# A change to a kernel

A Trainium2 kernel in Tile for eight cores. Each change is traced through the code before it is run; then its result is given, and at the end why.

## The inputs

From the reference program:

~~~python
D_MODEL = 1024
BATCH = 1
SEQ = 2048
DEPTH = 1
D_MIX = D_MODEL
D_RG = D_MIX // 2
D_ML = D_MIX - D_RG
RG_BLOCKS = 8
RG_BLOCK_DIM = D_RG // RG_BLOCKS
RG_C = 8.0
ML_HEADS = 4
ML_HEAD_DIM = D_ML // ML_HEADS
ML_CHUNK = 64
CONV_WIDTH = 4
D_FF = 4 * D_MODEL
EPS = 1e-6
SPLIT_SIZES = (D_RG, D_RG, D_ML, D_ML, D_ML, D_ML, ML_HEADS, ML_HEADS)
D_IN = sum(SPLIT_SIZES)
kernel_name = "hymba_rglru_mlstm_sandwich_layer"
_drawn_inputs = setup_float32
def setup_float32(seed: int = 0) -> dict:
    key = jax.random.key(0)
    ks = jax.random.split(key, 24)
    f32 = jnp.float32
    nrm = lambda k, shape, scale: jax.random.normal(k, shape, f32) * scale
    gain = lambda k, shape: 1.0 + 0.02 * jax.random.normal(k, shape, f32)
    u = jax.random.uniform(ks[9], (DEPTH, D_RG), f32, 0.9, 0.999)
    p = u ** (1.0 / RG_C)
    rg_lambda = jnp.log(p) - jnp.log1p(-p)
    ml_fgate_b = jnp.linspace(3.0, 6.0, ML_HEADS, dtype=f32)[None, :] + nrm(ks[13], (DEPTH, ML_HEADS), 0.1)
    return {
        "x": jax.random.normal(ks[0], (BATCH, SEQ, D_MODEL), f32),
        "pre_mix_gain": gain(ks[1], (DEPTH, D_MODEL)),
        "w_in": nrm(ks[2], (DEPTH, D_MODEL, D_IN), D_MODEL ** -0.5),
        "rg_conv_w": nrm(ks[3], (DEPTH, CONV_WIDTH, D_RG), CONV_WIDTH ** -0.5),
        "rg_conv_b": nrm(ks[4], (DEPTH, D_RG), 0.02),
        "rg_gate_r_w": nrm(ks[5], (DEPTH, RG_BLOCKS, RG_BLOCK_DIM, RG_BLOCK_DIM), RG_BLOCK_DIM ** -0.5),
        "rg_gate_r_b": nrm(ks[6], (DEPTH, D_RG), 0.02),
        "rg_gate_i_w": nrm(ks[7], (DEPTH, RG_BLOCKS, RG_BLOCK_DIM, RG_BLOCK_DIM), RG_BLOCK_DIM ** -0.5),
        "rg_gate_i_b": nrm(ks[8], (DEPTH, D_RG), 0.02),
        "rg_lambda": rg_lambda,
        "ml_conv_w": nrm(ks[10], (DEPTH, CONV_WIDTH, 2 * D_ML), CONV_WIDTH ** -0.5),
        "ml_conv_b": nrm(ks[11], (DEPTH, 2 * D_ML), 0.02),
        "ml_igate_b": nrm(ks[12], (DEPTH, ML_HEADS), 0.1),
        "ml_fgate_b": ml_fgate_b,
        "rg_out_gain": gain(ks[14], (DEPTH, D_RG)),
        "ml_out_gain": gain(ks[15], (DEPTH, D_ML)),
        "w_out": nrm(ks[16], (DEPTH, D_MIX, D_MODEL), D_MIX ** -0.5),
        "post_mix_gain": gain(ks[17], (DEPTH, D_MODEL)),
        "pre_mlp_gain": gain(ks[18], (DEPTH, D_MODEL)),
        "mlp_w_up": nrm(ks[19], (DEPTH, D_MODEL, D_FF), D_MODEL ** -0.5),
        "mlp_w_down": nrm(ks[20], (DEPTH, D_FF, D_MODEL), D_FF ** -0.5),
        "post_mlp_gain": gain(ks[21], (DEPTH, D_MODEL)),
    }
def setup_float32(seed=0):
    import zlib
    import numpy as np
    out = dict(_drawn_inputs(seed))
    spreads = {}
    factors = {'rg_gate_r_b': 8.0,
     'rg_gate_i_b': 8.0,
     'ml_conv_b': 6.159,
     'ml_igate_b': 200.0,
     'rg_out_gain': 94.843,
     'ml_out_gain': 83.651,
     'post_mix_gain': 10.297,
     'pre_mlp_gain': 41.835,
     'post_mlp_gain': 55.589}
    for name, (base, spread) in spreads.items():
        noise = np.random.default_rng([zlib.crc32(name.encode()), seed]).standard_normal(out[name].shape)
        drawn = base * np.exp(spread * noise) if base else spread * noise
        out[name] = __import__('jax').numpy.asarray(drawn.astype(out[name].dtype))
    for name, factor in factors.items():
        out[name] = (out[name] * factor).astype(out[name].dtype)
    return out
def setup_inputs():
    return {k: jnp.asarray(v).astype(jnp.bfloat16) for k, v in setup_float32(0).items()}
~~~

## The kernel

This version passes the check below. Parts that the changes do not touch are left out, as marked.

~~~python
from contextlib import ExitStack
import concourse.tile as tile
import concourse.bass as bass
from concourse import mybir
from concourse.replica_groups import get_cc_xor_peer_info
F32 = mybir.dt.float32
BF = mybir.dt.bfloat16
AF = mybir.ActivationFunctionType
OP = mybir.AluOpType
AX = mybir.AxisListType
NCORE = 8
T = 256
D = 1024
KT = 8
HALO = 3
TH = T + HALO
GROUP = [list(range(8))]
BIG = 1.0e30
LN_EPS = 1e-6
NW = 10
def input_shard_spec():
    return {}
def kernel(tc, ins, outs):
# ... lines 24 to 36 left out
    ):
        mx_guard = ExitStack()
        mx = mx_guard.enter_context(tc.sbuf_pool(name="mx", bufs=1))
        def pj(shape=(128, 512), dtype=F32, name="pj"):
            return ps.tile(list(shape), dtype, name=name, tag="pj", bufs=6)
        def tp(shape, dtype, name="tp"):
            return ps.tile(list(shape), dtype, name=name, tag="tp", bufs=2)
        def after(inst, *earlier):
            for e in earlier:
                tc.add_manual_dep(
                    inst.ins, e.ins.name,
                    mybir.DependencyInfo(mybir.DependencyClass.Sync, mybir.DependencyReason.DATA),
                    reason="paced load")
        V, S, G_, PE = nc.vector, nc.scalar, nc.gpsimd, nc.tensor
        h1 = apool.tile([128, 2, D], BF, name="h1")
        warm = h1[:, 0, 0:512]
        V.memset(warm, 0.0)
        sce = mx.tile([4, 8, 2], F32, name="sce")
        call = mx.tile([128, 8, 516], BF, name="call")
        ste = mx.tile([8, 8, 128], F32, name="ste")
# ... lines 57 to 60 left out
        def gather(dst, src, sem):
            return cc.remote_dma_broadcast_einops(dst, src, remote_sem=sem, repeat="R p f -> S p R f")
        xt = apool.tile([128, 2, D], BF, name="xt")
        xh = apool.tile([24, 128], BF, name="xh")
# ... lines 65 to 71 left out
        w_up = ins["mlp_w_up"][0].rearrange("(k p) f -> p k f", p=128)
        w_dn = ins["mlp_w_down"][0].rearrange("(k p) d -> p k d", p=128)
        loads = []
        def load8(name, src, k, *deps):
            t = wpool.tile([128, 4096], BF, name=name, tag="w8k", bufs=NW)
            v = t[:].rearrange("p (k e) -> p k e", k=k)
            d = nc.sync.dma_start(out=v, in_=src)
            after(d, *loads[-2:-1], *deps)
            loads.append(d)
            return v
        def load_win(name, c0):
            return load8(name, w_in[:, :, c0:c0 + 512], KT)
        gbc = {}
        for nm in ("pre_mix_gain", "post_mix_gain", "pre_mlp_gain", "post_mlp_gain"):
            gbc[nm] = cpool.tile([128, D], BF, name="g_" + nm)
        mog = cpool.tile([128, 512], BF, name="mog")
        S.dma_start(out=gbc["pre_mix_gain"][:], in_=ins["pre_mix_gain"][0:1, :].to_broadcast([128, D]))
        wif8 = wpool.tile([128, KT, 8], BF, name="wif8")
        nc.sync.dma_start(out=wif8[:], in_=w_in[:, :, 3072:3080])
        w_rx = load_win("w_rx", 0)
        prm = [cpool.tile([64, 128], BF, name="prm0"), cpool.tile([32, 128], BF, name="prm1")]
        V.memset(prm[0][:], 0.0)
        V.memset(prm[1][:], 0.0)
        gw = cpool.tile([128, 4, 2, 128], BF, name="gw")
# ... lines 96 to 98 left out
        def prow(key, src, eng, part):
            n = src.shape[0]
            r = fill[part]
            eng.dma_start(out=prm[part][r:r + n, :], in_=src)
            rows[key] = r + 64 * part
            fill[part] += n
        prow("rcw", ins["rg_conv_w"][0].rearrange("w (t c) -> (w t) c", c=128), S, 0)
        prow("mcw", ins["ml_conv_w"][0].rearrange("w (t c) -> (w t) c", c=128), S, 0)
        eps0 = cpool.tile([128, 1], F32, name="eps0")
        V.memset(eps0[:], 1.0)
        tch = cpool.tile([128, 1], F32, name="tch")
        S.activation(tch[:], eps0[:], AF.Sqrt)
        prow("mcb", ins["ml_conv_b"][0].rearrange("(t c) -> t c", c=128), S, 1)
        prow("lam", ins["rg_lambda"][0].rearrange("(t c) -> t c", c=128), S, 1)
        ident = cpool.tile([128, 128], BF, name="ident")
        G_.memset(ident[:], 0.0)
        G_.affine_select(out=ident[:], in_=ident[:], pattern=[[-1, 128]], compare_op=OP.not_equal,
                         fill=1.0, base=0, channel_multiplier=1)
        blk = cpool.tile([24, 3, 8], F32, name="blk")
        G_.memset(blk[:], 1.0)
        G_.affine_select(out=blk[:], in_=blk[:], pattern=[[-8, 3], [0, 8]], compare_op=OP.is_ge,
                         fill=0.0, base=0, channel_multiplier=1)
        G_.affine_select(out=blk[:], in_=blk[:], pattern=[[8, 3], [0, 8]], compare_op=OP.is_ge,
                         fill=0.0, base=7, channel_multiplier=-1)
        prow("gain", ins["pre_mix_gain"][0].rearrange("(k c) -> k c", c=128), G_, 0)
        prow("rcb", ins["rg_conv_b"][0].rearrange("(t c) -> t c", c=128), G_, 0)
        ifb_b = cpool.tile([36, 1], BF, name="ifb_b")
        G_.dma_start(out=ifb_b[32:36, :], in_=ins["ml_fgate_b"][0].rearrange("(h o) -> h o", o=1))
        prow("rbr", ins["rg_gate_r_b"][0].rearrange("(t c) -> t c", c=128), G_, 1)
        prow("rbi", ins["rg_gate_i_b"][0].rearrange("(t c) -> t c", c=128), G_, 1)
        gwd = []
        for gi, nm in enumerate(("rg_gate_r_w", "rg_gate_i_w")):
            src = ins[nm][0].rearrange("(t two) i j -> two i t j", two=2)
            for half in range(2):
                gwd.append(G_.dma_start(
                    out=gw[half * 64:(half + 1) * 64, :, gi, half * 64:(half + 1) * 64], in_=src[half]))
        prow("rog", ins["rg_out_gain"][0].rearrange("(t c) -> t c", c=128), G_, 1)
        G_.dma_start(out=ifb_b[0:4, :], in_=ins["ml_igate_b"][0].rearrange("(h o) -> h o", o=1))
        w_k = load8("w_k", w_in[:, :, 1536:2048], KT, gwd[3])
        w_v = load_win("w_v", 2048)
        w_q = load_win("w_q", 1024)
        w_rg = load_win("w_rg", 512)
        w_o = load_win("w_o", 2560)
        tab = cpool.tile([128, 16], F32, name="tab")
        V.memset(tab[:, 0:8], 1.0)
        V.memset(tab[:, 8:16], 0.0)
        pm = cpool.tile([128, 8], F32, name="pm")
        V.tensor_copy(pm[:], tab[:, bass.ds(8 - pid_dve, 8)])
        mhalf = cpool.tile([128, 4], F32, name="mhalf")
        V.memset(mhalf[:], -0.5)
        epsd = cpool.tile([128, 1], F32, name="epsd")
        V.memset(epsd[:], LN_EPS)
        onepe = cpool.tile([128, 1], F32, name="onepe")
        V.memset(onepe[:], 0.25 * (1.0 + 2.0 ** -23))
        wif = wpool.tile([128, KT, 36], BF, name="wif")
        V.memset(wif[:], 0.0)
        junk = apool.tile([128, D], BF, name="junk")
        pwm = pj((128, 512), F32, "pwm")
        def heat(n):
            for i in range(n):
                PE.matmul(pwm[:], lhsT=h1[:, 0, 0:128], rhs=warm, start=True, stop=True)
        heat(10)
        def rstd_of(ss, n, name):
            p, f = ss.shape
            t = wk.tile([p, f], F32, name=name + "_l")
            S.activation(t[:], ss, AF.Sqrt, bias=epsd[:p, :], scale=1.0 / n)
            o = wk.tile([p, f], F32, name=name)
            V.reciprocal(o[:], t[:])
            return o
        uT = mx.tile([128, KT, TH], BF, name="uT")
        cp = cpool.tile([128, 96], F32, name="cp")
        cpb = cpool.tile([128, 64], BF, name="cpb")
        pp0 = tp((128, 64), BF, "pp0")
        PE.transpose(pp0[:], prm[0][:], ident[:64, :64])
        def P(key, i):
            c = rows[key] + i
            return cp[:, c:c + 1]
        def P4(key, n=4):
            return cp[:, rows[key]:rows[key] + n]
        ssqs, ssh = [wk.tile([128, 1], F32, name="ssq") for b in range(2)], wk.tile([24, 1], F32, name="ssh")
        rsl = [wk.tile([128, 1], F32, name="rsl") for b in range(2)]
        rshl = wk.tile([24, 1], F32, name="rshl")
        psh = pj((24, 1), F32, "psh")
        xgs = [wk.tile([128, D], BF, name="xg", tag="xg") for b in range(2)]
        pts = [tp((128, KT, 128), BF, "pt") for b in range(2)]
        sl = [slice(HALO + b * 128, HALO + (b + 1) * 128) for b in range(2)]
        def x_sq(b):
            S.activation(junk[:], xt[:, b, :], AF.Square, accum_out=ssqs[b][:])
            S.activation(rsl[b][:], ssqs[b][:], AF.Sqrt, bias=epsd[:], scale=1.0 / D)
        def x_gain(b):
            V.tensor_tensor(xgs[b][:], xt[:, b, :], gbc["pre_mix_gain"][:], OP.mult)
        def x_scale(b):
            V.reciprocal(rsl[b][:], rsl[b][:])
            V.tensor_scalar(xgs[b][:], xgs[b][:], rsl[b][:], None, OP.mult)
            for k in range(KT):
                PE.transpose(pts[b][:, k, :], xgs[b][:, k * 128:(k + 1) * 128], ident[:])
# ... lines 195 to 215 left out
        xgh = wk.tile([24, 128], BF, name="xgh")
# ... lines 217 to 219 left out
        ifb = cpool.tile([36, 1], F32, name="ifb")
        nfb = cpool.tile([36, 1], F32, name="nfb")
        V.tensor_scalar(nfb[32:36, :], ifb_b[32:36, :], -1.0, None, OP.mult)
        def dgt(tag, name):
            return mx.tile([128, 16, 128], BF, name=name, tag=tag, bufs=1)
        def diag(eng, out, col0, nt, lo, hi):
            wv = cpb[:, col0:col0 + 4 * nt].rearrange("p (w t) -> p t w", w=4)
            for t in range(lo, hi):
                eng.tensor_tensor(out[:, 4 * (t % 4):4 * (t % 4) + 4, :], ident[:].unsqueeze(1).to_broadcast([128, 4, 128]),
                                  wv[:, t, :].unsqueeze(2).to_broadcast([128, 4, 128]), OP.mult)
# ... lines 230 to 232 left out
        nbr = cpool.tile([128, 4], F32, name="nbr")
        nbi = cpool.tile([128, 4], F32, name="nbi")
        hcb = cpool.tile([128, 8], F32, name="hcb")
        n8 = cpool.tile([128, 4], F32, name="n8")
        n8x = cpool.tile([128, 4], F32, name="n8x")
        def params_b():
# ... lines 239 to 243 left out
            ll = wk.tile([128, 4], F32, name="ll")
# ... lines 245 to 257 left out
        identf = cpool.tile([128, 128], F32, name="identf")
        G_.tensor_copy(identf[:], ident[:])
        sp = mx.tile([4, T], F32, name="sp")
        S.activation(sp[:], pif[32:36, :], AF.Softplus, bias=nfb[32:36, :], scale=-1.0)
        bigm = cpool.tile([128, 128], BF, name="bigm")
        G_.memset(bigm[:], 0.0)
        G_.affine_select(out=bigm[:], in_=bigm[:], pattern=[[1, 128]], compare_op=OP.is_ge,
                         fill=BIG, base=0, channel_multiplier=-1)
        dm = cpool.tile([4, 4, 9], F32, name="dm")
        G_.memset(dm[:], 0.0)
        G_.affine_select(out=dm[:], in_=dm[:], pattern=[[-1, 4], [0, 9]], compare_op=OP.not_equal,
                         fill=1.0, base=0, channel_multiplier=1)
        ones4 = cpool.tile([4, 128], F32, name="ones4")
        G_.memset(ones4[:], 1.0)
        vau = mx.tile([128, 2, 4, 129], BF, name="vau")
        G_.memset(vau[:, :, :, 128:129], 1.0)
        sel = cpool.tile([68, 4, 128], BF, name="sel")
# ... lines 275 to 278 left out
        G3 = mx.tile([68, T], BF, name="G3")
        G_.memset(G3[:], 0.0)
        onesb = cpool.tile([128, 128], BF, name="onesb")
        G_.memset(onesb[:], 1.0)
        diag(G_, dgk, rows["mcw"], 8, 4, 8)
        Fn = mx.tile([4, T], F32, name="Fn")
        gg = mx.tile([4, T], F32, name="gg")
        Gl = mx.tile([4, T], F32, name="Gl")
        sc = mx.tile([4, 2], F32, name="sc")
        ngm = mx.tile([4, 1], F32, name="ngm")
        kwr = sp
        def gates_a():
            V.tensor_tensor_scan(Fn[:], sp[:], sp[:], 0.0, OP.add, OP.max)
            V.scalar_tensor_tensor(gg[:], pif[0:4, :], ifb[0:4, :], Fn[:], OP.add, OP.add)
        def gates_b():
            V.tensor_tensor_scan(Gl[:], gg[:], gg[:], -3.0e38, OP.max, OP.max)
            V.tensor_scalar(sc[:, 0:1], Fn[:, T - 1:T], -1.0, None, OP.mult)
            scd = V.tensor_copy(sc[:, 1:2], Gl[:, T - 1:T])
            V.tensor_scalar(ngm[:], sc[:, 1:2], -1.0, None, OP.mult)
            inc = gather(sce[:], sc[:], s0)
            cc.wait_inc(s0, inc, acquire=[sce[:]])
            return scd
        def mm_ch(w, t, name="pc"):
            p = pj((128, TH), F32, name)
            for k in range(KT):
                PE.matmul(p[:], lhsT=w[:, k, t * 128:(t + 1) * 128], rhs=uT[:, k, :],
                          start=(k == 0), stop=(k == KT - 1))
            return p
        def evac(p, eng):
            u = wk.tile([128, TH], BF, name="cu", bufs=3)
            if eng is S:
                S.copy(u[:], p[:])
            else:
                eng.tensor_copy(u[:], p[:])
            return u
        def dconv(u, t, dg):
            y = pj((128, T), F32, "py")
            for w_ in range(4):
                PE.matmul(y[:], lhsT=dg[:, 4 * t + w_, :], rhs=u[:, w_:w_ + T], start=(w_ == 0), stop=(w_ == 3))
            return y
        kT = mx.tile([128, 4, T], BF, name="kT")
        qT = mx.tile([128, 4, T], BF, name="qT")
        st = mx.tile([128, 4, 2], F32, name="st")
        aa = mx.tile([128, 4, T], F32, name="aa")
        ix = mx.tile([128, 4, T], F32, name="ix")
        a2 = mx.tile([128, 4, T], F32, name="a2")
        rsum = mx.tile([128, 4], F32, name="rsum")
        def rg_post(t, y):
            xc = wk.tile([128, T], BF, name="xc", tag="t512", bufs=4)
            S.activation(xc[:], y[:], AF.Identity, bias=P("rcb", t))
            return xc
        def rg_gate_mm(t, xc):
            p = pj((128, 2, T), F32, "pg")
            for g in range(2):
                PE.matmul(p[:, g, :], lhsT=gw[:, t, g, :], rhs=xc[:], start=True, stop=True)
            return p
        def rg_gate_post(t, p, xc):
            er = wk.tile([128, T], F32, name="er", tag="t1k", bufs=4)
            S.activation(er[:], p[:, 0, :], AF.Tanh, bias=nbr[:, t:t + 1], scale=0.5, accum_out=rsum[:, t:t + 1])
            ei = wk.tile([128, T], F32, name="ei", tag="t1k", bufs=4)
            S.activation(ei[:], p[:, 1, :], AF.Tanh, bias=nbi[:, t:t + 1], scale=0.5)
            S.activation(aa[:, t, :], er[:], AF.Exp, bias=n8[:, t:t + 1], scale=n8[:, t:t + 1])
            G_.tensor_tensor(a2[:, t, :], aa[:, t, :], aa[:, t, :], OP.mult)
            V.scalar_tensor_tensor(ix[:, t, :], ei[:], 1.0, xc[:], OP.add, OP.mult)
        def rg_sqrt(t2):
            s2_ = slice(2 * t2, 2 * t2 + 2)
            S.activation(a2[:, s2_, :], a2[:, s2_, :], AF.Sqrt, bias=onepe[:], scale=-0.25)
            for t in range(2 * t2, 2 * t2 + 2):
                G_.tensor_tensor(ix[:, t, :], ix[:, t, :], a2[:, t, :], OP.mult)
        def rg_scan(t2):
            for t in range(2 * t2, 2 * t2 + 2):
                V.tensor_tensor_scan(a2[:, t, :], aa[:, t, :], ix[:, t, :], 0.0, OP.mult, OP.add)
        def qk_conv(u, t, dg, b0):
            y = pj((128, T), F32, "py")
            for w_ in range(4):
                PE.matmul(y[:], lhsT=dg[:, 4 * t + w_, :], rhs=u[:, w_:w_ + T], start=(w_ == 0), stop=(w_ == 3))
            return y, hcb[:, b0 + t:b0 + t + 1]
        def silu(dst, t, y):
            py, bias = y
            yb = wk.tile([128, T], BF, name="yb", tag="t512", bufs=4)
            S.activation(yb[:], py[:], AF.Identity, bias=bias)
            e = wk.tile([128, T], F32, name="e", tag="t1k", bufs=4)
            S.activation(e[:], yb[:], AF.Tanh)
            V.scalar_tensor_tensor(dst[:, t, :], e[:], 1.0, yb[:], OP.add, OP.mult)
# ... lines 363 to 369 left out
        p2 = mm_ch(w_rx, 2)
        u2 = evac(p2, V)
        gates_a()
        y1 = dconv(u1, 1, dgr)
# ... lines 374 to 387 left out
        x3 = rg_post(3, y3)
        g2 = rg_gate_mm(2, x2)
        rg_gate_post(2, g2, x2)
        S.activation(kwr[:], gg[:], AF.Exp, bias=ngm[:])
        pk1 = mm_ch(w_k, 1)
        uk1 = evac(pk1, V)
# ... lines 394 to 398 left out
        V.tensor_tensor(rsum[:], rsum[:], n8[:], OP.mult)
        V.tensor_tensor(rsum[:], rsum[:], n8x[:], OP.add)
        S.activation(st[:, :, 0], rsum[:], AF.Exp)
        pk2 = mm_ch(w_k, 2)
        uk2 = evac(pk2, V)
        yk1 = qk_conv(uk1, 1, dgk, 4)
        silu(kT, 1, yk1)
        ptk = tp((128, 4, 4), F32, "ptk")
        for b in range(2):
            PE.transpose(ptk[:, b, :], kwr[:, b * 128:(b + 1) * 128], identf[:4, :4])
            PE.transpose(ptk[:, 2 + b, :], gg[:, b * 128:(b + 1) * 128], identf[:4, :4])
        gt = mx.tile([128, 4, 4], F32, name="gt")
        V.tensor_copy(gt[:], ptk[:])
        def gtok(b, h):
            return gt[:, 2 + b, h:h + 1]
        Fm = mx.tile([4, 8], F32, name="Fm")
        V.tensor_tensor(Fm[:], sce[:, :, 0], pm[:4, :], OP.mult)
        cum = mx.tile([4, 8], F32, name="cum")
        V.tensor_tensor_scan(cum[:], ones4[:, :8], Fm[:], 0.0, OP.mult, OP.add)
        pk3 = mm_ch(w_k, 3)
        uk3 = evac(pk3, V)
        yk2 = qk_conv(uk2, 2, dgk, 4)
        silu(kT, 2, yk2)
        Dm = mx.tile([4, 8], F32, name="Dm")
        V.tensor_tensor(Dm[:], Fm[:], cum[:], OP.subtract)
        V.tensor_scalar(Dm[:], Dm[:], cum[:, 7:8], None, OP.add)
        tm = mx.tile([4, 8], F32, name="tm")
        V.tensor_tensor(tm[:], Dm[:], sce[:, :, 1], OP.add)
        mb = mx.tile([4, 8], F32, name="mb")
        V.tensor_scalar(mb[:], pm[:4, :], -1.0, BIG, OP.add, OP.mult)
        V.tensor_tensor(tm[:], tm[:], mb[:], OP.add)
        wr = mx.tile([4, 9], F32, name="wr")
        mi = wr[:, 8:9]
        mx8 = mx.tile([4, 1], F32, name="mx8")
        V.tensor_reduce(mx8[:], tm[:], AX.X, OP.max)
        V.tensor_tensor(mi, mx8[:], cum[:, 7:8], OP.max)
        nmi = mx.tile([4, 1], F32, name="nmi")
        V.tensor_scalar(nmi[:], mi, -1.0, None, OP.mult)
        G = mx.tile([4, T], F32, name="G")
        gr = mx.tile([4, T], F32, name="gr")
        V.tensor_scalar(G[:], Gl[:], mi, None, OP.max)
        def mm_tok(w, b):
            p = pj()
            for k in range(KT):
                PE.matmul(p[:], lhsT=uT[:, k, HALO + b * 128:HALO + (b + 1) * 128], rhs=w[:, k, :],
                          start=(k == 0), stop=(k == KT - 1))
            return p
        qs = mx.tile([128, 4, T], BF, name="qs")
        SP = [mx.tile([128, 384], BF, name="SP%d" % h) for h in range(4)]
        def att_g(h):
            pG = pj((128, T), F32, "pG")
            PE.matmul(pG[:], lhsT=sel[:, h, :], rhs=G3[:], start=True, stop=True)
            return pG
        def att_s(h):
            pS = pj((128, 384), F32, "pS")
            PE.matmul(pS[:, 0:T], lhsT=kT[:, h, 0:128], rhs=qT[:, h, :], start=True, stop=True)
            PE.matmul(pS[:, T:384], lhsT=kT[:, h, 128:T], rhs=qT[:, h, 128:T], start=True, stop=True)
            return pS
        def att_p(h, pG):
            w1 = wk.tile([128, T], BF, name="w1", tag="t512", bufs=4)
            arg = wk.tile([128, 384], F32, name="arg")
            ar3 = arg[:].rearrange("p (a s) -> p a s", a=3)[:, 0:3:2, :]
            V.scalar_tensor_tensor(arg[:, 0:128], pG[:, 0:128], gtok(0, h), bigm[:], OP.subtract, OP.add)
            V.scalar_tensor_tensor(arg[:, 256:384], pG[:, 128:256], gtok(1, h), bigm[:], OP.subtract, OP.add)
            S.activation(w1[:], pG[:], AF.Exp, bias=wB[:, h, 8:9], scale=-1.0)
            S.activation(arg[:, 128:256], pG[:, 128:256], AF.Exp, bias=gtok(0, h), scale=-1.0)
            S.activation(ar3, ar3, AF.Exp, scale=-1.0)
            return w1, arg
        def att_f(h, pS, w1, arg):
            V.tensor_tensor(SP[h][:], pS[:], arg[:], OP.mult)
            G_.tensor_tensor(qs[:, h, :], qT[:, h, :], w1[:], OP.mult)
        gel = mx.tile([128, 4, T], BF, name="gel")
        so = mx.tile([128, 2, 512], BF, name="so")
        def gate_mm(t2):
            p = pj((128, 2, T), F32, "pgt")
            for i in range(2):
                t = 2 * t2 + i
                for k in range(KT):
                    PE.matmul(p[:, i, :], lhsT=w_rg[:, k, t * 128:(t + 1) * 128], rhs=uT[:, k, HALO:],
                              start=(k == 0), stop=(k == KT - 1))
            return p
        def dg_c(h):
            G_.tensor_tensor(dgC[h // 2][:, (h % 2) * 8:(h % 2) * 8 + 8, :],
                             ident[:].unsqueeze(1).to_broadcast([128, 8, 128]),
                             wB[:, h, 0:8].unsqueeze(2).to_broadcast([128, 8, 128]), OP.mult)
        def o_gate(b):
            po = mm_tok(w_o, b)
            S.activation(so[:, b, :], po[:], AF.Tanh, scale=0.5)
            G_.tensor_scalar(so[:, b, :], so[:, b, :], 0.5, 0.5, OP.mult, OP.add)
# ... lines 488 to 490 left out
        S.activation(wr[:, 0:8], tm[:], AF.Exp, bias=nmi[:])
        S.copy(vau[:, 0, :, 0:128], pv0[:].rearrange("p (h e) -> p h e", h=4))
        pv1 = mm_tok(w_v, 1)
        S.copy(vau[:, 1, :, 0:128], pv1[:].rearrange("p (h e) -> p h e", h=4))
        wx = mx.tile([4, 4, 9], F32, name="wx")
        V.tensor_tensor(wx[:], dm[:], wr[:].unsqueeze(1).to_broadcast([4, 4, 9]), OP.mult)
        rg_sqrt(0)
        rg_sqrt(1)
        kw = mx.tile([128, 2, 4, 128], BF, name="kw")
        for b in range(2):
            pt = tp((128, 4, 128), BF, "ptkk")
            for h in range(4):
                PE.transpose(pt[:, h, :], kT[:, h, b * 128:(b + 1) * 128], ident[:])
            V.tensor_tensor(kw[:, b, :, :], pt[:], gt[:, b, :].unsqueeze(2).to_broadcast([128, 4, 128]), OP.mult)
        pq0 = mm_ch(w_q, 0)
        uq0 = evac(pq0, V)
# ... lines 507 to 509 left out
        V.tensor_tensor(G3[64:68, :], gr[:], G3[32:36, :], OP.subtract)
        pw = tp((128, 36), F32, "pw")
        PE.matmul(pw[:], lhsT=ones4[:], rhs=wx[:].rearrange("p a b -> p (a b)"), start=True, stop=True)
        cloc = mx.tile([128, 4, 129], BF, name="cloc")
        for hp in range(2):
            p = pj((128, 2, 129), F32, "pcl")
            for i in range(2):
                h = hp * 2 + i
                for b in range(2):
                    PE.matmul(p[:, i, :], lhsT=kw[:, b, h, :], rhs=vau[:, b, h, :],
                              start=(b == 0), stop=(b == 1))
            sent = V.tensor_copy(cloc[:, 2 * hp:2 * hp + 2, :], p[:])
        inc = gather(call[:], cloc[:].rearrange("p h e -> p (h e)"), s1)
        cc.wait_inc(s1, inc, acquire=[call[:]])
        wB = mx.tile([128, 4, 9], F32, name="wB")
        V.tensor_copy(wB[:], pw[:].rearrange("p (a b) -> p a b", a=4))
        dgC = [dgt("dg0", "dgC0"), dgt("dg1", "dgC1")]
        wo = [load8("wo%d" % n, w_out[:, :, n * 512:(n + 1) * 512], KT, scd) for n in range(2)]
        for nm in ("post_mix_gain", "pre_mlp_gain", "post_mlp_gain"):
            nc.sync.dma_start(out=gbc[nm][:], in_=ins[nm][0:1, :].to_broadcast([128, D]))
        nc.sync.dma_start(out=mog[:], in_=ins["ml_out_gain"][0:1, :].to_broadcast([128, 512]))
        wup = [load8("wup%d" % j, w_up[:, :, j * 512:(j + 1) * 512], KT) for j in range(2)]
        pq1 = mm_ch(w_q, 1)
        uq1 = evac(pq1, V)
        yq0 = qk_conv(uq0, 0, dgq, 0)
# ... lines 535 to 537 left out
        rg_scan(0)
        dg_c(0)
        pq2 = mm_ch(w_q, 2)
        uq2 = evac(pq2, V)
        yq1 = qk_conv(uq1, 1, dgq, 0)
        pG1 = att_g(1)
        silu(qT, 1, yq1)
        pg0 = gate_mm(0)
        pS0 = att_s(0)
        att_f(0, pS0, *f0)
        f1 = att_p(1, pG1)
        rg_scan(1)
        V.tensor_copy(st[:, :, 1], a2[:, :, T - 1])
        dg_c(1)
        pq3 = mm_ch(w_q, 3)
        uq3 = evac(pq3, V)
        yq2 = qk_conv(uq2, 2, dgq, 0)
        pG2 = att_g(2)
        silu(qT, 2, yq2)
        pst = tp((8, 128), F32, "pst")
        PE.transpose(pst[:], st[:].rearrange("p t s -> p (t s)"), identf[:])
        stt = mx.tile([8, 128], F32, name="stt")
        V.tensor_copy(stt[:], pst[:])
        inc = gather(ste[:], stt[:], s2)
        cc.wait_inc(s2, inc, acquire=[ste[:]])
        pS1 = att_s(1)
        att_f(1, pS1, *f1)
        f2_ = att_p(2, pG2)
        dg_c(2)
        o_gate(0)
        yq3 = qk_conv(uq3, 3, dgq, 0)
        pG3 = att_g(3)
        silu(qT, 3, yq3)
        pS2 = att_s(2)
        att_f(2, pS2, *f2_)
        f3 = att_p(3, pG3)
        dg_c(3)
        ms = Gl
        V.tensor_tensor(ms[:], Fn[:], G[:], OP.subtract)
        fl = Gl
        S.activation(fl[:], ms[:], AF.Exp)
        pg1 = gate_mm(1)
        pS3 = att_s(3)
        att_f(3, pS3, *f3)
        S.activation(gel[:, 0:2, :], pg0[:], AF.Gelu_apprx_tanh)
        S.activation(gel[:, 2:4, :], pg1[:], AF.Gelu_apprx_tanh)
        pfl = tp((128, 2, 4), F32, "pfl")
        for b in range(2):
            PE.transpose(pfl[:, b, :], fl[:, b * 128:(b + 1) * 128], identf[:4, :4])
        flt = mx.tile([128, 2, 4], F32, name="flt")
        V.tensor_scalar(flt[:], pfl[:], float(128 ** 0.5), None, OP.mult)
        psr = tp((128, 8, 8), F32, "psr")
        for c in range(8):
            PE.transpose(psr[:, c, :], ste[:, c, :], identf[:8, :8])
        am = mx.tile([128, 4, 8], F32, name="am")
        hm_ = mx.tile([128, 4, 8], F32, name="hm_")
        psv = psr[:].rearrange("p c (t s) -> p t c s", s=2)
        pmb = pm[:].unsqueeze(1).to_broadcast([128, 4, 8])
        V.tensor_scalar(am[:], psv[:, :, :, 0], -1.0, None, OP.add)
        V.tensor_tensor(hm_[:], psv[:, :, :, 1], pmb, OP.mult)
        V.tensor_tensor(am[:], am[:], pmb, OP.mult)
        V.tensor_scalar(am[:], am[:], 1.0, None, OP.add)
        V.memset(am[:, :, 0:1], 0.0)
        hs = mx.tile([128, 32], F32, name="hs")
        V.tensor_tensor_scan(hs[:], am[:].rearrange("p t c -> p (t c)"), hm_[:].rearrange("p t c -> p (t c)"),
                             0.0, OP.mult, OP.add)
        cin = mx.tile([128, 4, 129], BF, name="cin")
        for hp in range(2):
            p = pj((128, 2, 129), F32, "pci")
            for i in range(2):
                h = hp * 2 + i
                for c in range(8):
                    PE.matmul(p[:, i, :], lhsT=dgC[h // 2][:, (h % 2) * 8 + c, :],
                              rhs=call[:, c, h * 129:(h + 1) * 129], start=(c == 0), stop=(c == 7))
            S.copy(cin[:, 2 * hp:2 * hp + 2, :], p[:])
        yT = apool.tile([128, 8, T], BF, name="yT")
        yg = kw[:].rearrange("p b h e -> p (b h e)").rearrange("p (t s) -> p t s", t=4)
        sqs = []
        for t in range(4):
            V.tensor_tensor_scan(a2[:, t, :], aa[:, t, :], ix[:, t, :], hs[:, t * 8 + 7:t * 8 + 8], OP.mult, OP.add)
            V.tensor_tensor(yg[:, t, :], a2[:, t, :], gel[:, t, :], OP.mult)
            sq = wk.tile([128, T], BF, name="sq", tag="t512", bufs=4)
            S.activation(sq[:], yg[:, t, :], AF.Square)
            S.activation(yT[:, t, :], yg[:, t, :], AF.Identity, scale=P("rog", t))
            sqs.append(sq)
        wup += [load8("wup%d" % j, w_up[:, :, j * 512:(j + 1) * 512], KT, sent) for j in range(2, 8)]
        wdn = [load8("wdn%d" % j, w_dn[:, j * 4:(j + 1) * 4, :], 4) for j in range(8)]
        def rg_norm():
            pss = tp((128, 2), F32, "pss")
            for b in range(2):
                for t in range(4):
                    PE.matmul(pss[:, b:b + 1], lhsT=sqs[t][:, b * 128:(b + 1) * 128], rhs=onesb[:, 0:1],
                              start=(t == 0), stop=(t == 3))
            inv = cpool.tile([128, 2], F32, name="inv")
            epb = cpool.tile([128, 2], F32, name="epb")
            ivn = cpool.tile([128, 2], F32, name="ivn")
            ive = cpool.tile([128, 2], F32, name="ive")
            V.tensor_scalar(inv[:], pss[:], 1.0 / 512, LN_EPS, OP.mult, OP.add)
            V.tensor_scalar(epb[:], inv[:], LN_EPS, None, OP.mult)
            V.reciprocal(inv[:], inv[:])
            V.tensor_scalar(ivn[:], inv[:], 1.0 / 128, None, OP.mult)
            V.tensor_scalar(ive[:], inv[:], LN_EPS, None, OP.mult)
            return inv, epb, ivn, ive
        def ml_mm(b):
            pns = []
            for hp in range(2):
                pn = pj((128, 2, 129), F32, "pn")
                for i in range(2):
                    h = hp * 2 + i
                    offs = [128 * b] + ([256] if b == 1 else [])
                    for jb, off in enumerate(offs):
                        PE.matmul(pn[:, i, :], lhsT=SP[h][:, off:off + 128],
                                  rhs=vau[:, jb, h, :], start=(jb == 0), stop=False)
                    PE.matmul(pn[:, i, :], lhsT=qs[:, h, b * 128:(b + 1) * 128], rhs=cin[:, h, :],
                              start=False, stop=True)
                pns.append(pn)
            return pns
        def ml_post(b, pns):
            den = wk.tile([128, 4], F32, name="den")
            hmt = wk.tile([128, 4, 128], F32, name="hmt")
            nss = wk.tile([128, 4], F32, name="nss")
            for hp in range(2):
                S.activation(den[:, 2 * hp:2 * hp + 2], pns[hp][:, :, 128], AF.Abs)
            V.tensor_tensor(den[:], den[:], flt[:, b, :], OP.max)
            V.reciprocal(den[:], den[:])
            for h in range(4):
                V.scalar_tensor_tensor(hmt[:, h, :], pns[h // 2][:, h % 2, 0:128], den[:, h:h + 1],
                                       so[:, b, h * 128:(h + 1) * 128], OP.mult, OP.mult)
                S.activation(junk[:, 0:128], hmt[:, h, :], AF.Square, accum_out=nss[:, h:h + 1])
            return hmt, nss
        def ml_norm(b, hmt, nss):
            rm = wk.tile([128, 4], F32, name="rm")
            V.tensor_scalar(rm[:], nss[:], ivn[:, b:b + 1], ive[:, b:b + 1], OP.mult, OP.add)
            G_.tensor_tensor(rm[:], rm[:], mhalf[:], OP.pow)
            ym = wk.tile([128, 4, 128], BF, name="ym", tag="b1k")
            for h in range(4):
                V.scalar_tensor_tensor(ym[:, h, :], hmt[:, h, :], rm[:, h:h + 1], mog[:, h * 128:(h + 1) * 128],
                                       OP.mult, OP.mult)
            return ym
        def ml_tr(b, ym):
            pt = tp((128, 4, 128), BF, "pty")
            for h in range(4):
                PE.transpose(pt[:, h, :], ym[:, h, :], ident[:])
            S.copy(yT[:, 4:6, b * 128:(b + 1) * 128], pt[:, 0:2, :])
            V.tensor_copy(yT[:, 6:8, b * 128:(b + 1) * 128], pt[:, 2:4, :])
        vT = apool.tile([128, KT, T], BF, name="vT")
        ep2 = [cpool.tile([128, 1], F32, name="ep2_%d" % b) for b in range(2)]
        pos = {}
        def op_mm(b, half):
            for n in range(2):
                if half == 0:
                    pos[b, n] = pj((128, 512), F32, "po")
                for k in range(4 * half, 4 * half + 4):
                    PE.matmul(pos[b, n][:], lhsT=yT[:, k, b * 128:(b + 1) * 128], rhs=wo[n][:, k, :],
                              start=(k == 0), stop=(k == KT - 1))
        def vnorm(b):
            p2 = [pos[b, 0], pos[b, 1]]
            ss = wk.tile([128, 2], F32, name="ss2")
            for n in range(2):
                S.activation(junk[:, n * 512:(n + 1) * 512], p2[n][:], AF.Square, accum_out=ss[:, n:n + 1])
            s1_ = wk.tile([128, 1], F32, name="s1_")
            V.tensor_tensor(s1_[:], ss[:, 0:1], ss[:, 1:2], OP.add)
            rs = wk.tile([128, 1], F32, name="rs2")
            V.tensor_scalar(rs[:], s1_[:], 1.0 / D, epb[:, b:b + 1], OP.mult, OP.add)
            G_.tensor_tensor(rs[:], rs[:], mhalf[:, 0:1], OP.pow)
            vb = wk.tile([128, D], BF, name="vb", tag="xg")
            for n in range(2):
                c = slice(n * 512, (n + 1) * 512)
                tt = wk.tile([128, 512], BF, name="sandt", tag="b1k")
                V.scalar_tensor_tensor(tt[:], p2[n][:], rs[:], gbc["post_mix_gain"][:, c], OP.mult, OP.mult)
                V.tensor_tensor(h1[:, b, c], tt[:], xt[:, b, c], OP.add)
                V.tensor_tensor(vb[:, c], h1[:, b, c], gbc["pre_mlp_gain"][:, c], OP.mult)
            return vb
        def vtr(b, vb):
            for n in range(2):
                pt = tp((128, 4, 128), BF, "ptv")
                for k in range(4):
                    PE.transpose(pt[:, k, :], vb[:, (4 * n + k) * 128:(4 * n + k + 1) * 128], ident[:])
                S.copy(vT[:, 4 * n:4 * n + 2, b * 128:(b + 1) * 128], pt[:, 0:2, :])
                V.tensor_copy(vT[:, 4 * n + 2:4 * n + 4, b * 128:(b + 1) * 128], pt[:, 2:4, :])
        pn0 = ml_mm(0)
        inv, epb, ivn, ive = rg_norm()
        hm0 = ml_post(0, pn0)
        o_gate(1)
        pn1 = ml_mm(1)
        ym0 = ml_norm(0, *hm0)
        op_mm(0, 0)
        ml_tr(0, ym0)
        hm1 = ml_post(1, pn1)
        op_mm(0, 1)
        ym1 = ml_norm(1, *hm1)
        op_mm(1, 0)
        vb0 = vnorm(0)
        ml_tr(1, ym1)
        op_mm(1, 1)
        vtr(0, vb0)
        cc_guard.close()
        mx_guard.close()
        ml = stack.enter_context(tc.sbuf_pool(name="ml", bufs=1, reuse_waits="tile"))
        ffT = ml.tile([128, 32, T], BF, name="ffT")
        def up(p, f2, lo, hi):
            for i in range(2):
                f = 2 * f2 + i
                for k in range(KT):
                    PE.matmul(p[:, i, lo:hi], lhsT=wup[f // 4][:, k, (f % 4) * 128:(f % 4 + 1) * 128],
                              rhs=vT[:, k, lo:hi], start=(k == 0), stop=(k == KT - 1))
        def relu2(p, f2):
            rl = wk.tile([128, 2, T], BF, name="rl")
            S.activation(rl[:], p[:], AF.Relu)
            V.tensor_tensor(ffT[:, 2 * f2:2 * f2 + 2, :], rl[:], rl[:], OP.mult)
        NA = 4
        pua = [pj((128, 2, T), F32, "pu") for f2 in range(NA)]
        for f2 in range(NA):
            up(pua[f2], f2, 0, 128)
        vb1 = vnorm(1)
        vtr(1, vb1)
        for f2 in range(NA):
            up(pua[f2], f2, 128, T)
            relu2(pua[f2], f2)
        for b in range(2):
            ssq = wk.tile([128, 1], F32, name="ssq3")
            S.activation(junk[:], h1[:, b, :], AF.Square, accum_out=ssq[:])
            V.tensor_scalar(ep2[b][:], ssq[:], 1.0 / D, LN_EPS, OP.mult, OP.add)
            V.tensor_tensor(ep2[b][:], ep2[b][:], ep2[b][:], OP.mult)
            V.tensor_scalar(ep2[b][:], ep2[b][:], LN_EPS, None, OP.mult)
        for f2 in range(NA, 16):
            p = pj((128, 2, T), F32, "pu")
            up(p, f2, 0, T)
            relu2(p, f2)
        ov = out[0].rearrange("(c b p) d -> p c b d", c=8, b=2)
        every = [ml.tile([128, 7, D], BF, name="every%d" % b) for b in range(2)]
        obs = [ml.tile([128, D], BF, name="ob%d" % b) for b in range(2)]
        with tc.collective(replica_groups=GROUP, shared_outs=[every[0][:], every[1][:]], sems=2) as fc:
            fc.wait_entry_barrier(synchronizes=[every[0][:], every[1][:]])
            for b in range(2):
                ob = obs[b]
                ss = wk.tile([128, 2], F32, name="ss2")
                tt = wk.tile([128, D], BF, name="tt", tag="xg")
                ps2 = []
                for n in range(2):
                    c = slice(n * 512, (n + 1) * 512)
                    p = pj()
                    for f in range(32):
                        PE.matmul(p[:], lhsT=ffT[:, f, b * 128:(b + 1) * 128],
                                  rhs=wdn[f // 4][:, f % 4, c], start=(f == 0), stop=(f == 31))
                    S.activation(junk[:, c], p[:], AF.Square, scale=float(D ** -0.5), accum_out=ss[:, n:n + 1])
                    V.tensor_tensor(tt[:, c], p[:], gbc["post_mlp_gain"][:, c], OP.mult)
                    if n == 0:
                        V.tensor_tensor(ss[:, 0:1], ss[:, 0:1], ep2[b][:], OP.add)
                rs = wk.tile([128, 1], F32, name="rs2")
                S.activation(rs[:], ss[:, 1:2], AF.Sqrt, bias=ss[:, 0:1])
                V.reciprocal(rs[:], rs[:])
                for n in range(2):
# ... lines 791 to 807 left out
~~~

## The check

Each version is built for the chip and then run in the instruction-level simulator with its race detector on. The run must end, and the outputs must be finite and agree with the reference within bounds. A version can fail by a data race, a semaphore race, a deadlock, NaN or inf, wrong values, a read of memory that it has not written, or a refusal by the build. The simulator fills memory that was never written with NaN and refuses most reads of bytes that still belong to an earlier tile. Tile gives a tile its slot at its first write; tiles of one tag take their slots in the order in which the code first writes them, while other ready work may be reordered; a deadlock over slots is found when the kernel is built. The race detector takes semaphore waits and drains, with what follows from them, as order. Queue order serves between TensorE's matmuls and transposes, except in the row-tile case below; on another engine it does not order a compute instruction's write after an earlier compute instruction's read, whatever the distance. It also counts as data races, when nothing orders them, two engines on one PSUM bank and 32-partition quadrant, reads included; two matmuls from different row tiles of one tiling mode into one bank and quadrant; and two Pool instructions in which different Q7 cores both read or both write the same 16 partitions, the cores being counted from each operand's start partition. A wait on an engine's compute instruction covers its earlier compute instructions. Most reads of SBUF or PSUM bytes last written under another tensor's name are refused, padding included.

## Change 1, to the kernel above

~~~diff
--- before.py
+++ after.py
@@ -138,6 +138,9 @@
         w_v = load_win("w_v", 2048)
         w_q = load_win("w_q", 1024)
         w_rg = load_win("w_rg", 512)
+        for nm in ("post_mix_gain", "pre_mlp_gain", "post_mlp_gain"):
+            nc.sync.dma_start(out=gbc[nm][:], in_=ins[nm][0:1, :].to_broadcast([128, D]))
+        nc.sync.dma_start(out=mog[:], in_=ins["ml_out_gain"][0:1, :].to_broadcast([128, 512]))
         w_o = load_win("w_o", 2560)
         tab = cpool.tile([128, 16], F32, name="tab")
         V.memset(tab[:, 0:8], 1.0)
@@ -403,6 +406,10 @@
         uk2 = evac(pk2, V)
         yk1 = qk_conv(uk1, 1, dgk, 4)
         silu(kT, 1, yk1)
+        gm, g2, x2g = gbc["post_mix_gain"], gbc["pre_mlp_gain"], h1
+        for b in range(2):
+            G_.tensor_tensor(x2g[:, b, :], xt[:, b, :], g2[:], OP.mult)
+        G_.tensor_tensor(g2[:], gm[:], g2[:], OP.mult)
         ptk = tp((128, 4, 4), F32, "ptk")
         for b in range(2):
             PE.transpose(ptk[:, b, :], kwr[:, b * 128:(b + 1) * 128], identf[:4, :4])
@@ -523,12 +530,9 @@
         cc.wait_inc(s1, inc, acquire=[call[:]])
         wB = mx.tile([128, 4, 9], F32, name="wB")
         V.tensor_copy(wB[:], pw[:].rearrange("p (a b) -> p a b", a=4))
-        dgC = [dgt("dg0", "dgC0"), dgt("dg1", "dgC1")]
+        dgC = [dgt("dg0", "dgC0"), dgt("dg2", "dgC1")]
         wo = [load8("wo%d" % n, w_out[:, :, n * 512:(n + 1) * 512], KT, scd) for n in range(2)]
-        for nm in ("post_mix_gain", "pre_mlp_gain", "post_mlp_gain"):
-            nc.sync.dma_start(out=gbc[nm][:], in_=ins[nm][0:1, :].to_broadcast([128, D]))
-        nc.sync.dma_start(out=mog[:], in_=ins["ml_out_gain"][0:1, :].to_broadcast([128, 512]))
-        wup = [load8("wup%d" % j, w_up[:, :, j * 512:(j + 1) * 512], KT) for j in range(2)]
+        wup = [load8("wup0", w_up[:, :, 0:512], KT, sent)]
         pq1 = mm_ch(w_q, 1)
         uq1 = evac(pq1, V)
         yq0 = qk_conv(uq0, 0, dgq, 0)
@@ -557,13 +561,14 @@
         pst = tp((8, 128), F32, "pst")
         PE.transpose(pst[:], st[:].rearrange("p t s -> p (t s)"), identf[:])
         stt = mx.tile([8, 128], F32, name="stt")
-        V.tensor_copy(stt[:], pst[:])
+        sent2 = V.tensor_copy(stt[:], pst[:])
         inc = gather(ste[:], stt[:], s2)
         cc.wait_inc(s2, inc, acquire=[ste[:]])
         pS1 = att_s(1)
         att_f(1, pS1, *f1)
         f2_ = att_p(2, pG2)
         dg_c(2)
+        dg_c(3)
         o_gate(0)
         yq3 = qk_conv(uq3, 3, dgq, 0)
         pG3 = att_g(3)
@@ -571,21 +576,22 @@
         pS2 = att_s(2)
         att_f(2, pS2, *f2_)
         f3 = att_p(3, pG3)
-        dg_c(3)
+        cin = mx.tile([128, 4, 129], BF, name="cin")
+        for hp in range(2):
+            p = pj((128, 2, 129), F32, "pci")
+            for i in range(2):
+                h = hp * 2 + i
+                for c in range(8):
+                    PE.matmul(p[:, i, :], lhsT=dgC[h // 2][:, (h % 2) * 8 + c, :],
+                              rhs=call[:, c, h * 129:(h + 1) * 129], start=(c == 0), stop=(c == 7))
+            (S.copy if hp else V.tensor_copy)(cin[:, 2 * hp:2 * hp + 2, :], p[:])
+        pg1 = gate_mm(1)
+        pS3 = att_s(3)
+        att_f(3, pS3, *f3)
         ms = Gl
         V.tensor_tensor(ms[:], Fn[:], G[:], OP.subtract)
         fl = Gl
         S.activation(fl[:], ms[:], AF.Exp)
-        pg1 = gate_mm(1)
-        pS3 = att_s(3)
-        att_f(3, pS3, *f3)
-        S.activation(gel[:, 0:2, :], pg0[:], AF.Gelu_apprx_tanh)
-        S.activation(gel[:, 2:4, :], pg1[:], AF.Gelu_apprx_tanh)
-        pfl = tp((128, 2, 4), F32, "pfl")
-        for b in range(2):
-            PE.transpose(pfl[:, b, :], fl[:, b * 128:(b + 1) * 128], identf[:4, :4])
-        flt = mx.tile([128, 2, 4], F32, name="flt")
-        V.tensor_scalar(flt[:], pfl[:], float(128 ** 0.5), None, OP.mult)
         psr = tp((128, 8, 8), F32, "psr")
         for c in range(8):
             PE.transpose(psr[:, c, :], ste[:, c, :], identf[:8, :8])
@@ -601,26 +607,31 @@
         hs = mx.tile([128, 32], F32, name="hs")
         V.tensor_tensor_scan(hs[:], am[:].rearrange("p t c -> p (t c)"), hm_[:].rearrange("p t c -> p (t c)"),
                              0.0, OP.mult, OP.add)
-        cin = mx.tile([128, 4, 129], BF, name="cin")
-        for hp in range(2):
-            p = pj((128, 2, 129), F32, "pci")
-            for i in range(2):
-                h = hp * 2 + i
-                for c in range(8):
-                    PE.matmul(p[:, i, :], lhsT=dgC[h // 2][:, (h % 2) * 8 + c, :],
-                              rhs=call[:, c, h * 129:(h + 1) * 129], start=(c == 0), stop=(c == 7))
-            S.copy(cin[:, 2 * hp:2 * hp + 2, :], p[:])
         yT = apool.tile([128, 8, T], BF, name="yT")
         yg = kw[:].rearrange("p b h e -> p (b h e)").rearrange("p (t s) -> p t s", t=4)
+        for t in range(4):
+            V.tensor_tensor_scan(a2[:, t, :], aa[:, t, :], ix[:, t, :], hs[:, t * 8 + 7:t * 8 + 8], OP.mult, OP.add)
+        o_gate(1)
+        S.activation(gel[:, 0:2, :], pg0[:], AF.Gelu_apprx_tanh)
+        S.activation(gel[:, 2:4, :], pg1[:], AF.Gelu_apprx_tanh)
+        S.activation(tch[:], eps0[:], AF.Sqrt)
+        pfl = tp((128, 2, 4), F32, "pfl")
+        for b in range(2):
+            PE.transpose(pfl[:, b, :], fl[:, b * 128:(b + 1) * 128], identf[:4, :4])
+        flt = mx.tile([128, 2, 4], F32, name="flt")
+        V.tensor_scalar(flt[:], pfl[:], float(128 ** 0.5), None, OP.mult)
         sqs = []
         for t in range(4):
-            V.tensor_tensor_scan(a2[:, t, :], aa[:, t, :], ix[:, t, :], hs[:, t * 8 + 7:t * 8 + 8], OP.mult, OP.add)
             V.tensor_tensor(yg[:, t, :], a2[:, t, :], gel[:, t, :], OP.mult)
             sq = wk.tile([128, T], BF, name="sq", tag="t512", bufs=4)
             S.activation(sq[:], yg[:, t, :], AF.Square)
-            S.activation(yT[:, t, :], yg[:, t, :], AF.Identity, scale=P("rog", t))
             sqs.append(sq)
-        wup += [load8("wup%d" % j, w_up[:, :, j * 512:(j + 1) * 512], KT, sent) for j in range(2, 8)]
+        for t in range(4):
+            if t < 2:
+                G_.tensor_scalar(yT[:, t, :], yg[:, t, :], P("rog", t), None, OP.mult)
+            else:
+                S.activation(yT[:, t, :], yg[:, t, :], AF.Identity, scale=P("rog", t))
+        wup += [load8("wup%d" % j, w_up[:, :, j * 512:(j + 1) * 512], KT, sent2) for j in range(1, 8)]
         wdn = [load8("wdn%d" % j, w_dn[:, j * 4:(j + 1) * 4, :], 4) for j in range(8)]
         def rg_norm():
             pss = tp((128, 2), F32, "pss")
@@ -654,25 +665,27 @@
             return pns
         def ml_post(b, pns):
             den = wk.tile([128, 4], F32, name="den")
-            hmt = wk.tile([128, 4, 128], F32, name="hmt")
+            z = wk.tile([128, 4, 128], BF, name="z")
+            zm = wk.tile([128, 4, 128], BF, name="zm")
             nss = wk.tile([128, 4], F32, name="nss")
             for hp in range(2):
                 S.activation(den[:, 2 * hp:2 * hp + 2], pns[hp][:, :, 128], AF.Abs)
+                V.tensor_tensor(z[:, 2 * hp:2 * hp + 2, :], pns[hp][:, :, 0:128],
+                                so[:, b, hp * 256:(hp + 1) * 256].rearrange("p (h e) -> p h e", h=2), OP.mult)
             V.tensor_tensor(den[:], den[:], flt[:, b, :], OP.max)
             V.reciprocal(den[:], den[:])
+            G_.tensor_tensor(zm[:].rearrange("p h e -> p (h e)"), z[:].rearrange("p h e -> p (h e)"), mog[:], OP.mult)
             for h in range(4):
-                V.scalar_tensor_tensor(hmt[:, h, :], pns[h // 2][:, h % 2, 0:128], den[:, h:h + 1],
-                                       so[:, b, h * 128:(h + 1) * 128], OP.mult, OP.mult)
-                S.activation(junk[:, 0:128], hmt[:, h, :], AF.Square, accum_out=nss[:, h:h + 1])
-            return hmt, nss
-        def ml_norm(b, hmt, nss):
+                S.activation(junk[:, 0:128], z[:, h, :], AF.Square, scale=den[:, h:h + 1], accum_out=nss[:, h:h + 1])
+            return zm, den, nss
+        def ml_norm(b, zm, den, nss):
             rm = wk.tile([128, 4], F32, name="rm")
-            V.tensor_scalar(rm[:], nss[:], ivn[:, b:b + 1], ive[:, b:b + 1], OP.mult, OP.add)
-            G_.tensor_tensor(rm[:], rm[:], mhalf[:], OP.pow)
+            S.activation(rm[:], nss[:], AF.Sqrt, bias=ive[:, b:b + 1], scale=ivn[:, b:b + 1])
+            V.reciprocal(rm[:], rm[:])
+            V.tensor_tensor(rm[:], rm[:], den[:], OP.mult)
             ym = wk.tile([128, 4, 128], BF, name="ym", tag="b1k")
             for h in range(4):
-                V.scalar_tensor_tensor(ym[:, h, :], hmt[:, h, :], rm[:, h:h + 1], mog[:, h * 128:(h + 1) * 128],
-                                       OP.mult, OP.mult)
+                V.tensor_scalar(ym[:, h, :], zm[:, h, :], rm[:, h:h + 1], None, OP.mult)
             return ym
         def ml_tr(b, ym):
             pt = tp((128, 4, 128), BF, "pty")
@@ -690,40 +703,44 @@
                 for k in range(4 * half, 4 * half + 4):
                     PE.matmul(pos[b, n][:], lhsT=yT[:, k, b * 128:(b + 1) * 128], rhs=wo[n][:, k, :],
                               start=(k == 0), stop=(k == KT - 1))
+        rsv = [wk.tile([128, 1], F32, name="rsv") for b in range(2)]
         def vnorm(b):
-            p2 = [pos[b, 0], pos[b, 1]]
             ss = wk.tile([128, 2], F32, name="ss2")
             for n in range(2):
-                S.activation(junk[:, n * 512:(n + 1) * 512], p2[n][:], AF.Square, accum_out=ss[:, n:n + 1])
-            s1_ = wk.tile([128, 1], F32, name="s1_")
-            V.tensor_tensor(s1_[:], ss[:, 0:1], ss[:, 1:2], OP.add)
-            rs = wk.tile([128, 1], F32, name="rs2")
-            V.tensor_scalar(rs[:], s1_[:], 1.0 / D, epb[:, b:b + 1], OP.mult, OP.add)
-            G_.tensor_tensor(rs[:], rs[:], mhalf[:, 0:1], OP.pow)
+                S.activation(junk[:, n * 512:(n + 1) * 512], pos[b, n][:], AF.Square, scale=float(D ** -0.5),
+                             accum_out=ss[:, n:n + 1])
+                if n == 0:
+                    V.tensor_tensor(ss[:, 0:1], ss[:, 0:1], epb[:, b:b + 1], OP.add)
+            S.activation(rsv[b][:], ss[:, 1:2], AF.Sqrt, bias=ss[:, 0:1])
+            V.reciprocal(rsv[b][:], rsv[b][:])
             vb = wk.tile([128, D], BF, name="vb", tag="xg")
             for n in range(2):
                 c = slice(n * 512, (n + 1) * 512)
-                tt = wk.tile([128, 512], BF, name="sandt", tag="b1k")
-                V.scalar_tensor_tensor(tt[:], p2[n][:], rs[:], gbc["post_mix_gain"][:, c], OP.mult, OP.mult)
-                V.tensor_tensor(h1[:, b, c], tt[:], xt[:, b, c], OP.add)
-                V.tensor_tensor(vb[:, c], h1[:, b, c], gbc["pre_mlp_gain"][:, c], OP.mult)
+                V.scalar_tensor_tensor(vb[:, c], pos[b, n][:], rsv[b][:], g2[:, c], OP.mult, OP.mult)
             return vb
         def vtr(b, vb):
             for n in range(2):
-                pt = tp((128, 4, 128), BF, "ptv")
+                pt = tp((128, 4, 128), F32, "ptv")
                 for k in range(4):
-                    PE.transpose(pt[:, k, :], vb[:, (4 * n + k) * 128:(4 * n + k + 1) * 128], ident[:])
+                    c = slice((4 * n + k) * 128, (4 * n + k + 1) * 128)
+                    PE.matmul(pt[:, k, :], lhsT=x2g[:, b, c], rhs=ident[:], start=True, stop=False)
+                    PE.matmul(pt[:, k, :], lhsT=vb[:, c], rhs=ident[:], start=False, stop=True)
                 S.copy(vT[:, 4 * n:4 * n + 2, b * 128:(b + 1) * 128], pt[:, 0:2, :])
                 V.tensor_copy(vT[:, 4 * n + 2:4 * n + 4, b * 128:(b + 1) * 128], pt[:, 2:4, :])
+        def resid(b):
+            for n in range(2):
+                c = slice(n * 512, (n + 1) * 512)
+                tt = wk.tile([128, 512], BF, name="sandt", tag="b1k")
+                V.scalar_tensor_tensor(tt[:], pos[b, n][:], rsv[b][:], gm[:, c], OP.mult, OP.mult)
+                V.tensor_tensor(h1[:, b, c], tt[:], xt[:, b, c], OP.add)
         pn0 = ml_mm(0)
+        hm0 = ml_post(0, pn0)
+        pn1 = ml_mm(1)
         inv, epb, ivn, ive = rg_norm()
-        hm0 = ml_post(0, pn0)
-        o_gate(1)
-        pn1 = ml_mm(1)
         ym0 = ml_norm(0, *hm0)
+        hm1 = ml_post(1, pn1)
         op_mm(0, 0)
         ml_tr(0, ym0)
-        hm1 = ml_post(1, pn1)
         op_mm(0, 1)
         ym1 = ml_norm(1, *hm1)
         op_mm(1, 0)
@@ -731,6 +748,7 @@
         ml_tr(1, ym1)
         op_mm(1, 1)
         vtr(0, vb0)
+        resid(0)
         cc_guard.close()
         mx_guard.close()
         ml = stack.enter_context(tc.sbuf_pool(name="ml", bufs=1, reuse_waits="tile"))
@@ -751,6 +769,7 @@
             up(pua[f2], f2, 0, 128)
         vb1 = vnorm(1)
         vtr(1, vb1)
+        resid(1)
         for f2 in range(NA):
             up(pua[f2], f2, 128, T)
             relu2(pua[f2], f2)
~~~

### Trace

1. Hunks in order.
 - Three gain loads and `mog` move ahead of `w_o` on the sync queue.
 - New Pool block after `silu(kT, 1, yk1)`: it writes `h1` (as `x2g`) and `gbc["pre_mlp_gain"]` in place, and rebinds `g2`.
 - `dgC1` goes from tag `dg1` to `dg2`. `wup` starts with one load that depends on `sent`; the other seven depend on `sent2`.
 - `dg_c(3)`, the `cin` block and `o_gate(1)` move earlier. Gelu, `pfl` and `flt` move later. The scans split from the `yg` loop, and `yT` tiles 0 and 1 go to Pool.
 - `ml_post` and `ml_norm` use `z`, `zm`, `den`. `vnorm` writes `vb` and `rsv[b]` and no longer `h1`, `vtr` accumulates two products in F32 PSUM, and `resid` writes `h1`.
 - The tail order changes, with `resid(0)` and `resid(1)` added.

2. Name `g2`. It first holds `g2 = rg_gate_mm(2, x2)`, whose last printed use is `rg_gate_post(2, g2, x2)`, traced before the new block. `vnorm` then reads `g2[:, c]` as the gain product, and no later printed line rebinds `g2`. Closed by that order.

3. Who writes the gains before Pool reads them? The `dma_start` lines into `gbc[nm]` are now traced among the weight loads, far ahead of the Pool block, and use the same tile names. Moved loads left at the old place would have made the Pool block read memory that nothing had written; they move in the same diff. `mog` is likewise filled before `zm`. These loads share no slot with each other or with another tile, since `cpool` tiles have separate names.

4. Does `h1` keep its value until `vtr`? Earlier, `warm` was zeroed for `heat`; that is a tracked read under the name `h1`. The Pool block writes both halves: `x2g[:, b, :] = xt * g2`. `vtr(b)` reads `x2g[:, b, c]`, and `resid(b)` overwrites `h1[:, b, c]` afterwards: `vtr(0)` then `resid(0)`, `vtr(1)` then `resid(1)`. The final Square over `h1` follows `resid(1)`. The in-place `g2 = gm*g2` comes after both reads of the old `g2`; Tile draws the same-engine dependency. Each Pool operand starts at partition 0, so each Q7 core keeps its own 16 partitions.

5. Values of `vT`. Before: g2·(x + pos·rs·gm). Now x2g = x·g2, vb = pos·rs·(gm·g2), and the PE sums the two. `lhsT=x2g[:, b, c]` with `rhs=ident` gives the [feature, token] transpose. The result matches apart from bf16 rounding.

6. PSUM accumulation in `ptv`. Four groups share one bank: 4·128·4 = 2048 bytes. k=0: start, add, stop. k=1: start clears the bits of the bank, but group 0 is finished and its data stays, as the Trainium skill's PSUM page states (bits are cleared, not data). k=3 is alike. No two groups are open together. The evacuating S and V reads share a bank, and Tile serialises them.

7. Slots of `pj` (6). Are too many held in the tail? `pn0` 2 are freed by `ml_post(0)`, `pn1` 2 by `ml_post(1)`. Then `pos[0,*]` 2 and `pos[1,*]` 2. `resid(0)` is the last reader of `pos[0,*]` and is traced before `pua`. At the first pass of `up`, `pos[1,*]` holds 2 and `pua` takes 4, making 6. `vtr(1)` uses `tp`, and `vnorm(1)` and `resid(1)` need no `pj`. `f2=4` takes a slot freed by `resid(1)` or `relu2`. No cycle.

8. Slots of `pj` in the middle. `pg0` stays held through `po`, `py`, `pG3`, `pS2`, two `pci`, `pg1`, `pS3` and `po` of `o_gate(1)`. The held ones are `pg0` and `pg1`; every other tile has an S or V reader that waits on neither Gelu. At most two of six are pinned.

9. Tag `tp` (2 slots): `pst`, `psr`, `pfl`, then `pss`, `pty`. Each is drained by V or S lines directly after it. `psr` needs `ste`, whose `cc.wait_inc(s2, ...)` is traced well before. `pfl` needs `fl`, traced before `psr`.

10. Tag `dg2`. Which diagonal uses it stands in lines left out. If it is `dgq`, the first write of `dgC1` in `dg_c(2)` must outlast `qk_conv(uq3, 3, dgq, 0)`, traced later. Does that close a cycle? That convolution needs `uq3` (a V evacuation traced earlier), `dgq` and a `pj` slot; `silu(qT, 3)` is on S and V. `o_gate(0)` frees `po` through S. Nothing there needs `dgC1`, and its first reader, the `cin` block, comes later, so other ready work can proceed. If it is `dgr` or `dgk`, their last uses precede. If the tag were new, it would add 4 KiB, and the total cannot be formed.

11. Weight slots (`w8k`, 10). Six input weights, `wo0`, `wo1`, `wup0`: 9. `wup1` is the tenth. `wup2..7` take the six input weights' slots; `w_o` is the last, freed by the earlier `o_gate(1)`. `wdn0..1` need `wo` after `op_mm(1, 1)`, and `wdn2..7` need `wup0..5`, consumed by the `up` loop, which needs no `wdn`. `sent` and `sent2` exist before use, and no matmul on the path to them reads a later load.

12. `cin` early: it reads `dgC[0]`, `dgC[1]` and `call`. `dg_c(3)` is traced before it, so all 16 columns of `dgC1` are written. `call` is acquired by the `s1` wait. The first half goes out by V, the second by S, into disjoint slices.

13. `ml_post`. Formerly hmt = pn·den·so. Now z = pn·so, nss = sum of (z·den)² by a [128,1] scale, ym = z·mog·rm·den. Algebra agrees: rm = 1/sqrt(nss·ivn + ive) replaces pow -0.5. Each written slice of `z` has shape [128,2,128], from one PSUM input and `so` rearranged from 256 columns. Pool reads only SBUF. `den`, overwritten nowhere after the reciprocal, stays in use until `ml_norm`. bf16 `z` keeps the fp32 exponent range, so large gates do not overflow it newly. `z` plus `zm` takes 2048 bytes, the same as `hmt`.

14. `rg_norm` now follows `ml_post(0)` and `ml_mm(1)`, but still precedes `ml_norm(0)`, the first reader of `ivn`. `sqs` holds four `t512` slots; no other `t512` tile is written in between. `so[:, 1]` is written before `ml_post(1)`.

15. `vnorm`: the Square scale D^-0.5 gives the mean, `epb` is added to column 0, and Sqrt takes column 0 as bias. This equals the old sum/D + epb. `rsv[b]` is written before `resid(b)` and lives in `wk`, so `mx_guard.close()` does not touch it. `yT` on Pool uses a [128,1] F32 scalar: legal.

16. Weighing. The riskiest new accesses are the reuse of `h1` as `x2g`, closed by `resid` following `vtr`, and the `pos[1,*]` banks beside `pua`, closed by the count of exactly six. The `dg2` mapping leaves a small residue. The forecast is a pass.

Verdict before the run: it passes the check (chance of passing: 87 in 100).

### Result

The version passed the check.

## Why change 1 passed

A near version read memory that it had not written, or went out of bounds:

~~~text
concourse.bass_interp.WorkerFailure: Worker process crashed during simulation: 1 (exit code 1), 4 (exit code 1), 6 (exit code 1), 7 (exit code 1), 8 (exit code 1)
Worker 1 raised RuntimeError: Attempt to read data for sbuf tensor dgC1_694 (id: 135) accessed memory that's potentially conflicting with
- dgr_284 (line 227, id: 55)
(The other workers' errors are in this exception's `raised`, and on stderr.)
~~~

From that version to this one:

~~~diff
--- before.py
+++ after.py
@@ -569,4 +569,5 @@
         f2_ = att_p(2, pG2)
         dg_c(2)
+        dg_c(3)
         o_gate(0)
         yq3 = qk_conv(uq3, 3, dgq, 0)
~~~

The version holds because `dgC1` is fully written before it is read. `dg_c(h)` fills columns `(h % 2) * 8` to `(h % 2) * 8 + 8` of `dgC[h // 2]`, so `dg_c(2)` writes columns 0 to 7 and `dg_c(3)` columns 8 to 15. The change removes the old `dg_c(3)` after `f3 = att_p(3, pG3)` and puts the `cin` block there, whose products for h = 3 read columns 8 to 15. The added `dg_c(3)`, directly after `dg_c(2)`, is now their only writer.

The near version differs by that one line, so half of `dgC1` was never written. Its slot comes from tag `dg2`, and the message names the earlier holder of the bytes: `dgC1_694` conflicts with `dgr_284`. The deciding rule is the checker's, given by the check and the message: most reads of bytes last written under another tensor's name are refused, as this one is. With the line present, Tile orders the PE reads after the Pool writes of both halves. The passing kernel before the change had the same writer further down, still ahead of its later `cin` block.

On a chip. No chip run of this version is shown, and a pass in the simulator leaves that open.

The trace in hindsight. The forecast was right. Step 12 decided it: `dg_c(3)` "is traced before it, so all 16 columns of dgC1 are written", which is exactly what the near version lacked. Step 16 ranked `h1` and the six `pj` banks as riskier and did not name this access.

Step 1 leaves out the added `S.activation(tch[:], eps0[:], AF.Sqrt)`.

Step 10 rested on left-out lines for the holder of `dg2`. The message settles that: it is `dgr`, so the branches for `dgq` and for a new tag fall away. The pass settles that the builder found no slot cycle and no lack of space.

To carry over. When a change moves a block ahead of the calls that fill its operand, or removes one such call, list which call writes each column range of the operand and check that every range is written, under that tile's name, before the moved read.
